# A change to a kernel

A Trainium2 kernel in raw Bass. Each change is traced through the code before it is run; then its result is given, and at the end why.

## The inputs

From the reference program:

~~~python
D_MODEL = 1024
BATCH = 1
SEQ = 1024
DEPTH = 2
D_PLE = 256
N_MIXERS = 2
GDN_HEADS = 8
GDN_DK = 128
GDN_DV = 128
GDN_CONV = 4
GDN_CHUNK = 64
GDN_QK = GDN_HEADS * GDN_DK
GDN_V = GDN_HEADS * GDN_DV
GDN_IN = 2 * GDN_QK + 2 * GDN_V + 2 * GDN_HEADS
FOX_HEADS = 16
FOX_DH = 64
FOX_BLOCK = 128
FOX_W = FOX_HEADS * FOX_DH
FOX_IN = 4 * FOX_W + FOX_HEADS
N_GDN = (DEPTH + 1) // 2
N_FOX = DEPTH // 2
DN_ALPHA = (2 * DEPTH) ** 0.25
DN_BETA = (8 * DEPTH) ** -0.25
LN_EPS = 1e-5
RMS_EPS = 1e-6
kernel_name = 'hybrid_gdn_fox_deepnorm_ple'
F32 = jnp.float32
_drawn_inputs = setup_inputs
def setup_inputs(seed: int = 0) -> dict:
    key = jax.random.key(seed)
    ks = jax.random.split(key, 20)
    nrm = jax.random.normal
    x = nrm(ks[0], (BATCH, SEQ, D_MODEL), F32)
    p = nrm(ks[1], (DEPTH, BATCH, SEQ, D_PLE), F32)
    ln_g = 1.0 + 0.02 * nrm(ks[2], (DEPTH, D_MODEL), F32)
    ln_b = 0.02 * nrm(ks[3], (DEPTH, D_MODEL), F32)
    ple_w_gate = nrm(ks[4], (DEPTH, D_MODEL, D_MODEL), F32) * D_MODEL ** -0.5
    ple_w_proj = nrm(ks[5], (DEPTH, D_PLE, D_MODEL), F32) * D_PLE ** -0.5
    gdn_w_in = nrm(ks[6], (N_GDN, D_MODEL, GDN_IN), F32) * D_MODEL ** -0.5
    gdn_conv_w = nrm(ks[7], (N_GDN, GDN_CONV, 2 * GDN_QK + GDN_V), F32) * GDN_CONV ** -0.5
    gdn_a_log = jnp.log(jax.random.uniform(ks[8], (N_GDN, GDN_HEADS), F32, 1.0, 16.0))
    dt = jnp.exp(jax.random.uniform(ks[9], (N_GDN, GDN_HEADS), F32, np.log(1e-3), np.log(1e-1)))
    gdn_dt_bias = dt + jnp.log(-jnp.expm1(-dt))
    gdn_norm_g = 1.0 + 0.02 * nrm(ks[10], (N_GDN, GDN_DV), F32)
    gdn_w_out = nrm(ks[11], (N_GDN, GDN_V, D_MODEL), F32) * (GDN_V ** -0.5) * DN_BETA
    fox_w_in = nrm(ks[12], (N_FOX, D_MODEL, FOX_IN), F32) * D_MODEL ** -0.5
    fox_b_f = jax.random.uniform(ks[13], (N_FOX, FOX_HEADS), F32, 1.0, 5.0)
    fox_q_norm_g = 1.0 + 0.02 * nrm(ks[14], (N_FOX, FOX_DH), F32)
    fox_k_norm_g = 1.0 + 0.02 * nrm(ks[15], (N_FOX, FOX_DH), F32)
    fox_w_out = nrm(ks[16], (N_FOX, FOX_W, D_MODEL), F32) * (FOX_W ** -0.5) * DN_BETA
    return {'x': x, 'p': p, 'ln_g': ln_g, 'ln_b': ln_b, 'ple_w_gate': ple_w_gate,
            'ple_w_proj': ple_w_proj, 'gdn_w_in': gdn_w_in, 'gdn_conv_w': gdn_conv_w,
            'gdn_a_log': gdn_a_log, 'gdn_dt_bias': gdn_dt_bias, 'gdn_norm_g': gdn_norm_g,
            'gdn_w_out': gdn_w_out, 'fox_w_in': fox_w_in, 'fox_b_f': fox_b_f,
            'fox_q_norm_g': fox_q_norm_g, 'fox_k_norm_g': fox_k_norm_g, 'fox_w_out': fox_w_out}
def setup_inputs(seed=0):
    import zlib
    import numpy as np
    out = dict(_drawn_inputs(seed))
    spreads = {}
    factors = {'gdn_norm_g': 8.0, 'fox_q_norm_g': 8.0, 'fox_k_norm_g': 8.0}
    for name, (base, spread) in spreads.items():
        noise = np.random.default_rng([zlib.crc32(name.encode()), seed]).standard_normal(out[name].shape)
        drawn = base * np.exp(spread * noise) if base else spread * noise
        out[name] = __import__('jax').numpy.asarray(drawn.astype(out[name].dtype))
    for name, factor in factors.items():
        out[name] = (out[name] * factor).astype(out[name].dtype)
    return out
~~~

## The kernel

This version passes the check below. Parts that the changes do not touch are left out, as marked.

~~~python
import numpy as np
from contextlib import ExitStack
import concourse.bass as bass
from concourse import mybir
F32 = mybir.dt.float32
F32R = mybir.dt.float32r
ALU = mybir.AluOpType
ACT = mybir.ActivationFunctionType
P = 128
D = 1024
T = 1024
KT = D // P
NT = T // P
HALF = 512
# ... lines 15 to 20 left out
ALPHA = float((2 * 2) ** 0.25)
# ... lines 22 to 32 left out
    def sem(self, name):
        self.semaphores.append(self.nc.alloc_semaphore(f"{self.name}_{name}"))
        return self.semaphores[-1]
# ... lines 36 to 41 left out
    def start(self, sp):
        for to, source in self.loads:
            sp.dma_start(to, source).then_inc(self.semaphore, 16)
    def arrive(self, engine):
        engine.wait_ge(self.semaphore, 16 * len(self.loads))
class Step:
    def __init__(self, engine, own):
        self.engine, self.own, self.value = engine, own, {}
    def __call__(self, instruction, signal=None, ends=True):
        if not ends:
            return
        sem = self.own if signal is None else signal
# ... lines 54 to 58 left out
        step(pool.affine_select(out=ap, in_=ap, compare_op=compare, fill=fill, base=base,
                                pattern=pattern, channel_multiplier=multiplier))
    step(pool.memset(c["ident"][:], 0.0))
    step(pool.affine_select(out=c["ident"][:], in_=c["ident"][:], compare_op=ALU.not_equal, fill=1.0, base=0,
                            pattern=[[-1, P]], channel_multiplier=1), ident_made)
    step(pool.memset(c["tri"][:], 1.0))
    step(pool.affine_select(out=c["tri"][:], in_=c["tri"][:], compare_op=ALU.is_ge, fill=0.0, base=0,
                            pattern=[[1, P]], channel_multiplier=-1), ident_made)
# ... lines 67 to 73 left out
    step(pool.affine_select(out=view, in_=view, compare_op=ALU.not_equal, fill=-1.0, base=-1,
                            pattern=[[-2, P // 2]], channel_multiplier=1))
# ... lines 76 to 84 left out
def warm_up(pe, c, bank, rounds=9):
    for _ in range(rounds):
        pe.matmul(bank[:, 0:P], c["ident"][:], c["tri"][:], start=True, stop=True)
# ... lines 88 to 110 left out
def half_rows(ring):
    return ring[:].rearrange("p b (half n) -> p (b half) n", half=2)
# ... lines 113 to 136 left out
PARTS = 8
# ... lines 138 to 141 left out
def delta_net(nc, c, ring, turned_input, after, xh, xl, gates, w_in, gate_bias, a_log_dram, conv_w, norm_g, g_rows_dram, weights, qkvz_space, o_t,
              w_out, residual):
    with Phase(nc, "gdn") as ph:
        sb, ps, sem = ph.sb, ph.ps, ph.sem
        w_raw = column_blocks(ring)
        w_hi, w_lo = (by_columns(w) for w in weights)
# ... lines 148 to 172 left out
        unit = [ps(f"unit{n}", [P, HALF]) for n in range(2)]
        w0, w1, w2 = ps("w0", [P, T]), ps("w1", [P, T]), ps("w2", [P, T])
        w_loaded = [sem(f"w_loaded{n}") for n in range(2)]
# ... lines 176 to 182 left out
        w_high, w_low = sem("w_high"), sem("w_low")
        unit_made, unit_taken, conv_made = sem("unit_made"), sem("unit_taken"), sem("conv_made")
# ... lines 185 to 193 left out
        y_product, y_made, x_product, x_made = sem("y_product"), sem("y_made"), sem("x_product"), sem("x_made")
# ... lines 195 to 203 left out
        out_loaded, old_loaded = [sem(f"out_loaded{n}") for n in range(3)], [sem(f"old_loaded{n}") for n in range(2)]
        out_high, out_low, o_high, o_low = sem("out_high"), sem("out_low"), sem("o_high"), sem("o_low")
        part_made, part_taken = sem("part_made"), sem("part_taken")
# ... lines 207 to 215 left out
        def part_steps():
            steps = [(n, k) for k in range(H - 1) for n in range(2)]
            return steps + [(n, k) for n in range(2, PARTS) for k in range(H - 1)]
# ... lines 219 to 331 left out
        def _(pe):
# ... lines 333 to 384 left out
            def part_work(s):
# ... lines 386 to 394 left out
                for n, k in steps:
# ... lines 396 to 406 left out
                    if k == H - 2:
                        mm.then_inc(part_made, 1)
# ... lines 409 to 417 left out
            def head_work(p, s):
# ... lines 419 to 447 left out
                if 0 <= level < LEVELS:
# ... lines 449 to 470 left out
                    if what == 1:
                        pe.wait_ge(y_made, LEVELS * p + level + 1)
# ... lines 473 to 528 left out
        def _(act):
            step = Step(act, act_step)
            def high_part(j):
                act.wait_ge(w_loaded[j % 2], 16 * (j // 2 + 1))
                if j >= 2:
                    act.wait_ge(unit_made, 2 * j - 2)
                step(act.activation(w_hi[:, j % 2], w_raw[:, j % 2], ACT.Copy), w_high)
            def take_unit(it, u):
                n, block_n, half = 8 * it + u, 3 * it + u // 2, u % 2
                act.wait_ge(unit_made, n + 1)
# ... lines 539 to 605 left out
            def out_work(s):
                if s in O_PARTS:
                    t = O_PARTS.index(s)
                    act.wait_ge(o_done, H - 1)
                    if t >= 2:
                        act.wait_ge(part_made, 2 * t - 2)
# ... lines 612 to 616 left out
            early, late = slice(0, KT // 2), slice(KT // 2, KT)
            for k in range(KT):
# ... lines 619 to 625 left out
                if k == 1:
                    act.wait_ge(w_loaded[0], 16)
# ... lines 628 to 685 left out
        def _(dve):
# ... lines 687 to 691 left out
            early, late = slice(0, KT // 2), slice(KT // 2, KT)
            for k in range(KT):
# ... lines 694 to 701 left out
                if k == 1:
                    dve.wait_ge(w_high, 1)
# ... lines 704 to 730 left out
            def convolve(it, u, part):
                kind, half = u // 2, u % 2
                if part == 1:
                    dve.wait_ge(unit_taken, 8 * it + u + 1)
# ... lines 735 to 823 left out
            def take_part(n):
                t, cols = n // 2, slice(n % 2 * HALF, (n % 2 + 1) * HALF)
                dve.wait_ge(part_made, n + 1)
                dve.wait_ge(old_loaded[t % 2], 16 * (t // 2 + 1))
                step(dve.scalar_tensor_tensor(qkvz_space[:, t, cols], old(t)[:, cols], ALPHA, unit[n % 2][:],
                                              ALU.mult, ALU.add), part_taken)
            for it in range(H + 1):
                for s in range(STEPS):
# ... lines 832 to 835 left out
                    if it == H and s in TAKE_PARTS and s > AT_O_SUMS:
                        take_part(TAKE_PARTS.index(s))
                    if it >= 1:
                        head_work(it - 1, s)
                    if it == H and s in TAKE_PARTS and s < AT_O_SUMS:
                        take_part(TAKE_PARTS.index(s))
# ... lines 842 to 848 stand in the diff
        OB = 3
        o_hi, o_lo = sb("o_hi", [P, OB, KT, P], F32R), sb("o_lo", [P, OB, KT, P], F32R)
        old = sb("old", [P, 2, D])
# ... lines 852 to 856 left out
        w_loaded = [sem(f"w_loaded{n}") for n in range(RAW)]
# ... lines 858 to 860 left out
        w_high, w_low, o_high, o_low = sem("w_high"), sem("w_low"), sem("o_high"), sem("o_low")
        y_made, mixed_made = sem("y_made"), sem("mixed_made")
        var_made, rstd_made, scaled, x_made = sem("var_made"), sem("rstd_made"), sem("scaled"), sem("x_made")
        eps_made, half_made = sem("eps_made"), sem("half_made")
# ... lines 865 to 878 stand in the diff
                t = whole[n]
# ... lines 880 to 896 stand in the diff
            sp.wait_ge(lead_low, 2)
            more.start(sp)
        @block.tensor
        def _(pe):
            def multiply(i, k, halves=(0, 1)):
                if i >= 4:
                    pe.wait_ge(mixed_made, i - 3)
                y = out[i % 4]
                for half in halves:
                    if k not in own_ks(turns[i], half):
                        continue
                    first = k == own_ks(turns[i], half)[0]
                    cols = slice(half * HALF, (half + 1) * HALF)
                    pe.matmul(y[:, cols], o_hi[:, i % OB, k, :], w_hi[:, k, cols], start=first, stop=False)
# ... lines 911 to 927 stand in the diff
                    for half in range(2):
                        for k in range(KT):
                            multiply(i, k, (half,))
                    break
                for k in range(KT):
                    multiply(i, k)
            pe.wait_ge(mixed_made, 5)
            warm_up(pe, c, out[0], 20 if parts else 12)
        def halves(i):
            t = turns[i]
            for n, ks in enumerate(pieces(i)):
                yield pieces_before(i) + n, ks, o[:, ks, t * P:(t + 1) * P]
        @block.scalar
        def _(act):
            step = Step(act, act_step)
            def o_part(t):
                if t >= OB:
# ... lines 945 to 962 stand in the diff
            for t in range(NT):
                if t and t + 2 < NT:
                    o_part(t + 2)
# ... lines 966 to 976 left out
        def _(dve):
            step = Step(dve, dve_step)
            step(dve.memset(eps[:], LN_EPS), eps_made)
            def o_part(t):
                for n, ks, src in halves(t):
# ... lines 982 to 997 stand in the diff
                if i and i + 2 < NT:
                    o_part(i + 2)
                if t in whole:
                    dve.wait_ge(x_loaded[whole.index(t) % 2], 16 * (whole.index(t) // 2 + 1))
                if i >= 2:
                    dve.wait_ge(x_made, i - 1)
                for half in range(2):
                    cols = slice(half * HALF, (half + 1) * HALF)
                    if half == 0 and i == NT - 1:
                        dve.wait_ge(half_made, 1)
# ... lines 1008 to 1014 stand in the diff
                                                       out[i % 4][:, cols], ALU.mult, ALU.add)
                    step(mix, mixed_made if half else None)
                    step(dve.bn_stats(stats[:, b, half], row))
                step(dve.bn_aggr(final[:, 0:2] if i == NT - 1 else moments[:, b], stats[:, b]), var_made)
# ... lines 1019 to 1027 left out
        def _(pool):
# ... lines 1029 to 1037 left out
def gated_embedding(nc, c, ring, ahead, after, x1, p_turned, w_gate, w_proj, out_dram, xh, xl, stored, final, ln_g, ln_b, spare, weights, more, name):
    KP = p_turned.shape[0] // P
    with Phase(nc, name) as ph:
        sb, ps, sem = ph.sb, ph.ps, ph.sem
        RAW, KW = 4, KP + KT
        w_raw = half_rows(ring)
        w_hi, w_lo = sb("w_hi", [P, KT, D], F32R), sb("w_lo", [P, KT, D], F32R)
# ... lines 1045 to 1054 left out
        w_loaded = [sem(f"w_loaded{n}") for n in range(RAW)]
        p_loaded = [sem(f"p_loaded{n}") for n in range(2)]
        act_step, dve_step = sem("act_step"), sem("dve_step")
        w_high, w_low = sem("w_high"), sem("w_low")
        flipped, high, low = sem("flipped"), sem("high"), sem("low")
        p_high, p_low = sem("p_high"), sem("p_low")
        half_made = sem("half_made")
# ... lines 1062 to 1072 left out
        pieces = two("x1", 0) + two("x1", 1) + two("x1", 2)
# ... lines 1074 to 1090 left out
        def _(sp):
            def load_w(n):
                k, cols = n // 2, slice(n % 2 * HALF, (n % 2 + 1) * HALF)
                sp.wait_ge(w_low, n - FIRST - RAW + 1)
                sp.dma_start(w_raw[:, n % RAW], w_gate[(k - KP) * P:(k - KP + 1) * P, cols]).then_inc(w_loaded[n % RAW], 16)
# ... lines 1096 to 1102 left out
            sp.dma_start(gain[:], ln_g.partition_broadcast(P)).then_inc(ln_loaded, 16)
            sp.dma_start(shift[:], ln_b.partition_broadcast(P)).then_inc(ln_loaded, 16)
            if after:
                sp.wait_ge(w_low, 2 * KW - FIRST)
                after.start(sp)
            for t in range(NT):
# ... lines 1109 to 1112 left out
                sp.dma_start(out_dram[t * P:(t + 1) * P, :], x1[:, t]).then_inc(stored, 16)
# ... lines 1114 to 1116 left out
        def _(pe):
# ... lines 1118 to 1132 left out
            def multiply(out, hi, lo, k, first, end, halves=(0, 1)):
                for half in halves:
                    cols = slice(half * HALF, (half + 1) * HALF)
                    own_hi, own_lo = part(k, cols)
                    pe.matmul(out[:, cols], hi, own_hi, start=first, stop=False)
                    pe.matmul(out[:, cols], hi, own_lo, start=False, stop=False)
                    mm = pe.matmul(out[:, cols], lo, own_hi, start=False, stop=end)
                return mm
# ... lines 1141 to 1147 left out
            def gates(t, k, halves=(0, 1)):
                if k == 0:
                    pe.wait_ge(low, order[("x1", t, 1)] + 1)
# ... lines 1151 to 1153 left out
                if k == KT - 1:
                    mm.then_inc(gate_made if 1 in halves else half_made, 1)
# ... lines 1156 to 1158 left out
            for k in range(KT):
                pe.wait_ge(w_low, 2 * (k + 1))
# ... lines 1161 to 1187 left out
        def _(act):
# ... lines 1189 to 1206 left out
            def sigmoid(t, half):
                if t == NT - 1 and half == 0:
                    act.wait_ge(half_made, 1)
# ... lines 1210 to 1215 left out
            def high_weights(k):
                for n in (2 * k, 2 * k + 1):
                    if n < FIRST + RAW:
                        more.arrive(act)
                    else:
                        act.wait_ge(w_loaded[n % RAW], 16 * (n // RAW - 1))
# ... lines 1222 to 1253 left out
        def _(dve):
            step = Step(dve, dve_step)
            def low_part(piece):
                n = order[piece]
                dve.wait_ge(high, n + 1)
                hi, lo = targets(piece)
# ... lines 1260 to 1270 left out
            def add(t, half):
                dve.wait_ge(proj_made, t + 1)
                cols = slice(half * HALF, (half + 1) * HALF)
# ... lines 1274 to 1282 left out
            def low_weights(k):
                for n in (2 * k, 2 * k + 1):
                    hi, lo = part(k, slice(n % 2 * HALF, (n % 2 + 1) * HALF))
                    dve.wait_ge(w_high, n - FIRST + 1)
# ... lines 1287 to 1318 left out
FH = 16
DH = 64
PAIRS = FH // 2
WIDTH = FH * DH
def fox_values(nc, c, ring, ahead, after, xh, xl, w_in, b_f, c_rows, values, gate_z, weights, x2_stored, spare):
    with Phase(nc, "fv") as ph:
        sb, ps, sem = ph.sb, ph.ps, ph.sem
        KH, NW, SLOTS, ROUNDS = KT // 2, HALF // 2, 4, 2 * KT
        row_raw = half_rows(ring)
        w_hi, w_lo = weights
# ... lines 1329 to 1342 left out
        rows = spare
        f_rows = gate_z[0:FH, NT - 1]
        bank = [ps(f"bank{n}", [P, HALF]) for n in range(8)]
        row_loaded = [sem(f"row_loaded{n}") for n in range(SLOTS)]
# ... lines 1347 to 1351 left out
        w_high, w_low, mixed = sem("w_high"), sem("w_low"), sem("mixed")
# ... lines 1353 to 1379 left out
        def tokens(i, k):
            if i in (M1, M2, M3):
                ks, cols = (k if i == M1 else KH + k), slice(HALF, T) if i == M3 else slice(0, HALF)
# ... lines 1383 to 1392 left out
        def _(sp):
# ... lines 1394 to 1396 left out
            def load_row(m):
                cols = slice(2 * WIDTH + m // KT * HALF, 2 * WIDTH + (m // KT + 1) * HALF)
                if m >= SLOTS + LEAD_ROWS:
                    sp.wait_ge(row_low, m - SLOTS - LEAD_ROWS + 1)
                sp.dma_start(row_raw[:, m % SLOTS], w_in[m % KT * P:(m % KT + 1) * P, cols]
                             ).then_inc(row_loaded[m % SLOTS], 16)
            def load_pair(at, h, k):
                sp.dma_start(pair[at], weights(h, 0, k)).then_inc(pair_loaded[at], 16)
            def load_corner(h):
                for n in range(2):
                    sp.dma_start(corner[n], weights(h, 1, 0, range(2 * n, 2 * n + 2))).then_inc(corner_loaded, 16)
            def load_extra(h):
                sp.dma_start(extra[:], weights(h, 1, 1)).then_inc(extra_loaded, 16)
# ... lines 1410 to 1421 left out
            for h in range(PANELS):
                sp.wait_ge(w_low, PRODUCTS * h + M5 + 1)
                sp.wait_ge(mixed, MIXES * h + 5)
                load_extra(h)
                if h + 1 < PANELS:
                    sp.wait_ge(w_low, PRODUCTS * h + M7 + 1)
# ... lines 1428 to 1430 left out
                    sp.wait_ge(w_low, PRODUCTS * h + M4 + 1)
                    load_extra(h + 1)
                    sp.wait_ge(w_low, PRODUCTS * h + M3 + 1)
                    load_pair(h % 2, h + 1, 1)
            sp.wait_ge(w_low, PRODUCTS * PANELS)
# ... lines 1436 to 1438 left out
            sp.dma_start(c_rows, rows[:]).then_inc(stored, 16)
            sp.wait_ge(stored, 16)
        @block.tensor
        def _(pe):
# ... lines 1443 to 1481 left out
            def product(h, i):
                b = (PRODUCTS * h + i) % 2
                pe.wait_ge(w_low, PRODUCTS * h + i + 1)
# ... lines 1485 to 1542 left out
        def _(act):
            step = Step(act, act_step)
            def high_row(m):
                if m >= SLOTS:
                    act.wait_ge(row_loaded[m % SLOTS], 16 * (m // SLOTS))
# ... lines 1548 to 1639 left out
        def _(dve):
# ... lines 1641 to 1645 left out
            def low(h, i):
                g = PRODUCTS * h + i
                dve.wait_ge(w_high, g + 1)
# ... lines 1649 to 1668 left out
            def quarter(k_half, t_half, ks):
                rows_, cols = slice(k_half * KH + ks.start, k_half * KH + ks.stop), slice(t_half * HALF, (t_half + 1) * HALF)
# ... lines 1671 to 1695 left out
            def add(h, i):
# ... lines 1697 to 1725 left out
            for half in range(2):
                dve.wait_ge(tile_high, half + 1)
                hi, lo = tile_part(half)
# ... lines 1729 to 1741 left out
            for h in range(PANELS):
                for i in range(PRODUCTS):
# ... lines 1744 to 1759 left out
                    if h == PANELS - 1 and i == M3:
                        dve.wait_ge(lead_high, 1)
                        step(dve.tensor_tensor(lead_lo[:, 0], column_blocks(ring)[:, 0], lead_hi[:, 0].bitcast(F32),
                                               ALU.subtract), lead_low)
                    if i >= M5:
                        add(h, i)
                    if h == 0 and i == M3:
                        gate_totals()
# ... lines 1768 to 1774 stand in the diff
        w_hi, w_lo = (by_columns(w) for w in weights)
        qk = sb("qk", [P, 2, 2, T])
# ... lines 1777 to 1782 left out
        unit = ps("unit", [P, HALF])
# ... lines 1784 to 1787 left out
        w_loaded = [sem(f"w_loaded{n}") for n in range(2)]
# ... lines 1789 to 1792 left out
        w_high, w_low, unit_made, unit_taken = sem("w_high"), sem("w_low"), sem("unit_made"), sem("unit_taken")
        squared, crossed = sem("squared"), sem("crossed")
        summed, roots, normed = sem("summed"), sem("roots"), sem("normed")
        masked, scored, topped, exped = sem("masked"), sem("scored"), sem("topped"), sem("exped")
# ... lines 1797 to 1803 stand in the diff
            return range(2 if row(e) >= NT // 2 else 1)
        def piece(e, side, by):
# ... lines 1806 to 1834 left out
        def _(sp):
            def load(j):
                if j > 2:
                    sp.wait_ge(w_low, j - 2)
                sp.dma_start(w_raw[:, j % 2], w_in[:, columns(j)].rearrange("(k p) n -> p k n", p=P)
                             ).then_inc(w_loaded[j % 2], 16)
# ... lines 1841 to 1850 left out
            for it in range(PAIRS):
                for kind in range(2):
                    if 2 * it + kind + 2 < 2 * PAIRS:
                        load(2 * it + kind + 2)
# ... lines 1855 to 1861 stand in the diff
            def low_part(j):
                pool.wait_ge(w_high, j)
                step(pool.tensor_tensor(w_lo[:, j % 2], w_raw[:, j % 2], w_hi[:, j % 2].bitcast(F32),
                                        ALU.subtract), w_low)
# ... lines 1866 to 1873 left out
            def cross(p, kind):
                if p:
                    pool.wait_ge(weighed, 4 * (p - 1) + 2 + kind)
                pool.wait_ge(w_low, min(2 * p + 2, 2 * PAIRS - 1))
                for head in (1, 0):
                    pool.wait_ge(unit_taken, 4 * p + 2 * kind + 2 - head)
# ... lines 1880 to 1891 stand in the diff
                        low_part(2 * it + 2)
                if it < PAIRS:
# ... lines 1894 to 1896 left out
        def _(pe):
            done = [0]
            def project(it, s):
                u, k = s // KT, s % KT
                n, j, half = 4 * it + u, 2 * it + u // 2, u % 2
                if k == 0:
                    if j:
                        pe.wait_ge(w_low, j)
                    if n > 4:
                        pe.wait_ge(unit_taken, n)
                out, ts = unit_bank(it, u), slice(half * HALF, (half + 1) * HALF)
                pe.matmul(out, w_hi[:, j % 2, k, :], xh[:, k, ts], start=(k == 0), stop=False)
                pe.matmul(out, w_hi[:, j % 2, k, :], xl[:, k, ts], start=False, stop=False)
                mm = pe.matmul(out, w_lo[:, j % 2, k, :], xh[:, k, ts], start=False, stop=(k == KT - 1))
                if k == KT - 1:
                    mm.then_inc(unit_made, 1)
            def fill(steps):
# ... lines 1914 to 1928 stand in the diff
                pe.wait_ge(squared, 2 * p + kind + 1)
                pe.wait_ge(crossed, 2 * p + kind + 1)
                for half in range(2):
                    for head in range(2):
                        own, rows = quarter(head, half), slice(half * DH, (half + 1) * DH)
# ... lines 1934 to 1936 left out
            def score(p, e):
# ... lines 1938 to 1943 left out
                for at in range(0, width, HALF):
                    end = min(width, at + HALF)
                    for head in range(2):
                        rows = slice(head * DH, (head + 1) * DH)
                        mm = pe.matmul(scores[head][:, at:end], qk[rows, p % 2, 0, i * P:(i + 1) * P],
                                       qk[rows, p % 2, 1, at:end], start=True, stop=True)
                        if end == width:
                            mm.then_inc(scored, 1)
# ... lines 1952 to 1963 left out
            def weigh(p, b):
                pe.wait_ge(flip_a, sides_before(p, NT - 2 * b))
                pe.wait_ge(flip_d, sides_before(p, NT - 2 * b))
                if b % 2 and 2 * p + (b == 1):
                    pe.wait_ge(gated, 2 * p + (b == 1))
                for j in range(2 * b + 2):
                    lo = P if j == 2 * b + 1 else 0
# ... lines 1971 to 2020 left out
        def _(act):
            step = Step(act, act_step)
            done = [0]
            def high_part(j):
                if j < 2:
                    ahead[1].arrive(act)
                else:
                    act.wait_ge(w_loaded[j % 2], 16 * (j // 2))
                if j >= 2:
                    act.wait_ge(unit_made, 2 * j - 2)
                step(act.activation(w_hi[:, j % 2], w_raw[:, j % 2], ACT.Copy), w_high)
            def take_unit(it, u):
                n = 4 * it + u
                act.wait_ge(unit_made, n + 1)
# ... lines 2035 to 2054 left out
            def exponent(p, e, head):
                n = 2 * NT * p + 2 * e + head
                act.wait_ge(topped, n + 1)
# ... lines 2058 to 2063 stand in the diff
                step(act.activation(to, source, ACT.Copy), flip_a)
            nc.scalar.preload_act_table_set("natural_log_exp_and_others")
            act.wait_ge(ready, 1)
            for it in range(PAIRS + 2):
# ... lines 2068 to 2071 left out
                if it > PAIRS:
                    break
                if p >= 0:
# ... lines 2075 to 2082 stand in the diff
                        fill(4)
                        if p >= 0:
# ... lines 2085 to 2090 stand in the diff
                        if e < NT - 1:
                            fill(1)
                        if p >= 0 and side == 0:
# ... lines 2094 to 2101 left out
        def _(dve):
            step = Step(dve, dve_step)
            def highest(p, e, head):
                n = 2 * NT * p + 2 * e + head
                dve.wait_ge(scored, n + 1)
# ... lines 2107 to 2112 left out
                step(dve.tensor_tensor_reduce(probs[:, n % 3, blocks(e)], scores[head][:, blocks(e)],
                                              decay[:, head, blocks(e)], 1.0, 3e38, ALU.add, ALU.min,
                                              top[:, n % 4:n % 4 + 1]), topped)
            def take_turned(p, e, side):
# ... lines 2117 to 2122 stand in the diff
                step(dve.reciprocal(share[:], total[:, p % 2, es]))
                dve.wait_ge(weighed, 4 * p + 1)
                step(dve.tensor_copy(wide.rearrange("p (e h d) -> p e h d", e=4, h=2),
# ... lines 2126 to 2135 left out
            for it in range(1, PAIRS + 2):
# ... lines 2137 to 2147 left out
                for e in range(NT):
# ... lines 2149 to 2152 left out
                        gate(p, 0)
                    highest(p, e, 1)
                    if e == 5:
# ... lines 2156 to 2161 stand in the diff
    x2 = nc.dram_tensor("x2_scratch", (T, D), F32, kind="Internal").ap()
    with ExitStack() as ctx:
        x2_stored = ctx.enter_context(nc.semaphore("x2_stored"))
        output_stored = ctx.enter_context(nc.semaphore("output_stored"))
        sb = lambda n, s, d=F32: ctx.enter_context(nc.sbuf_tensor(n, s, d))
        c = {n: sb(n, [P, P]) for n in ("ident", "tri", "ones")}
        part_hi, part_lo = sb("part_hi", [P, KT, T], F32R), sb("part_lo", [P, KT, T], F32R)
        x1 = sb("x1", [P, NT, D])
        ring = sb("ring", [P, 2, D])
        final = sb("final", [P, P])
        weights = sb("weights_hi", [P, 4, HALF], F32R), sb("weights_lo", [P, 4, HALF], F32R)
        gdn_in, fox_in = a["gdn_w_in"][0], a["fox_w_in"][0]
        def ahead(name, loads):
            return Ahead(ctx.enter_context(nc.semaphore(f"{name}_ahead")), loads)
        def columns(w, starts):
            return [(column_blocks(ring)[:, n], w[:, at:at + P].rearrange("(k p) n -> p k n", p=P))
# ... lines 2178 to 2184 stand in the diff
        to_gate = [ahead(f"g{n}", [(half_rows(ring)[:, m], a["ple_w_gate"][n][m // 2 * P:(m // 2 + 1) * P,
                                                                                 m % 2 * HALF:(m % 2 + 1) * HALF])
                                   for m in range(4)]) for n in range(2)]
        to_attention = [ahead(f"fa{n}", columns(fox_in, (0, WIDTH))[n:n + 1]) for n in range(2)]
        with ExitStack() as gdn:
            sb1 = lambda n, s, d=F32: gdn.enter_context(nc.sbuf_tensor(n, s, d))
            o_t = sb1("o_t", [P, H, T])
            with ExitStack() as masks:
# ... lines 2193 to 2196 left out
                c["upper_mask"] = sb2("upper_mask", [P, P // 4])
                gates = {n: sb2(f"gates_{n}", [P, NT, H]) for n in ("beta", "g", "neg_beta_eg", "k_decay", "last")}
# ... lines 2199 to 2205 stand in the diff
                        (part_hi, part_lo), weights, to_gate[0], "e0")
        with ExitStack() as fox:
# ... lines 2208 to 2215 stand in the diff
_INS = ["x", "p_t", "ln_g", "ln_b", "ple_w_gate", "ple_w_proj", "gdn_w_in", "gdn_conv_w", "gdn_a_log", "gdn_dt_bias",
        "gdn_norm_g", "gdn_w_out", "fox_w_in", "fox_b_f", "fox_q_norm_g", "fox_k_norm_g", "fox_w_out", "x_t"]
# ... lines 2218 to 2233 left out
~~~

## The check

Each version is built for the chip and then run in the instruction-level simulator with its race detector on. The run must end, and the outputs must be finite and agree with the reference within bounds. A version can fail by a data race, a semaphore race, a deadlock, NaN or inf, wrong values, a read of memory that it has not written, or a refusal by the build. The simulator fills memory that was never written with NaN and refuses most reads of bytes that still belong to an earlier tile. The race detector takes semaphore waits and drains, with what follows from them, as order. Queue order serves between TensorE's matmuls and transposes, except in the row-tile case below; on another engine it does not order a compute instruction's write after an earlier compute instruction's read, whatever the distance. It also counts as data races, when nothing orders them, two engines on one PSUM bank and 32-partition quadrant, reads included; two matmuls from different row tiles of one tiling mode into one bank and quadrant; and two Pool instructions in which different Q7 cores both read or both write the same 16 partitions, the cores being counted from each operand's start partition. A wait on an engine's compute instruction covers its earlier compute instructions. Most reads of SBUF or PSUM bytes last written under another tensor's name are refused, padding included.

## Change 1, to the kernel above

~~~diff
--- before.py
+++ after.py
@@ -842,7 +842,7 @@
                     u, part = s // 8 - 1, (s % 8 - 1) // 2
                     if it < H and 0 <= u < 6 and s % 2 == 1 and part:
                         convolve(it, u, part)
-def mixer_out(nc, c, ring, ahead, after, o, parts, residual, w_out, ln_g, ln_b, w_hi, w_lo, x1, final, weights, lead, more, name):
+def mixer_out(nc, c, ring, ahead, after, o, parts, turns, early, todo, residual, w_out, ln_g, ln_b, w_hi, w_lo, x1, final, weights, lead, more, name):
     with Phase(nc, name) as ph:
         sb, ps, sem = ph.sb, ph.ps, ph.sem
         RAW, w_raw = 4, half_rows(ring)
@@ -865,14 +865,15 @@
         lead_high, lead_low = sem("lead_high"), sem("lead_low")
         lead_hi, lead_lo = (by_rows(w) for w in weights)
         block = ph.enter_context(nc.Block())
-        turns = (0, 4, 1, 5, 2, 6, 3, 7) if parts else tuple(range(NT))
-        whole = [t for t in turns if 2 * t + 1 >= parts]
+        whole = [t for t in turns if not {(t, 0), (t, 1)} <= early]
         def pieces(i):
             return [slice(KT - 1, KT)] if turns[i] not in whole else [slice(0, 4), slice(4, KT)]
         def pieces_before(i):
             return sum(len(pieces(n)) for n in range(i))
         def own_ks(t, half):
-            return range(KT - 1, KT) if 2 * t + half < parts else range(KT)
+            return range(KT - 1, KT) if (t, half) in early else range(KT)
+        def slot(n):
+            return (n - len(todo)) % RAW
         @block.sync
         def _(sp):
             def load_x(n):
@@ -880,17 +881,17 @@
                 if n >= 2:
                     sp.wait_ge(mixed_made, turns.index(whole[n - 2]) + 1)
                 sp.dma_start(old[:, n % 2], residual[t * P:(t + 1) * P, :]).then_inc(x_loaded[n % 2], 16)
-            if not parts:
-                for n in range(RAW, 2 * KT):
-                    k, cols = n // 2, slice(n % 2 * HALF, (n % 2 + 1) * HALF)
+            for n, (k, half) in enumerate(todo):
+                if n >= RAW:
                     sp.wait_ge(w_low, n - RAW + 1)
-                    sp.dma_start(w_raw[:, n % RAW], w_out[k * P:(k + 1) * P, cols]).then_inc(w_loaded[n % RAW], 16)
+                    sp.dma_start(w_raw[:, slot(n)], w_out[k * P:(k + 1) * P, half * HALF:(half + 1) * HALF]
+                                 ).then_inc(w_loaded[slot(n)], 16)
             load_x(0)
             load_x(1)
             sp.dma_start(gain[:], ln_g.partition_broadcast(P)).then_inc(ln_loaded, 16)
             sp.dma_start(shift[:], ln_b.partition_broadcast(P)).then_inc(ln_loaded, 16)
             if not parts:
-                sp.wait_ge(w_low, 2 * KT)
+                sp.wait_ge(w_low, len(todo))
                 after.start(sp)
             for n in range(2, len(whole)):
                 load_x(n)
@@ -911,17 +912,20 @@
                     pe.matmul(y[:, cols], o_hi[:, i % OB, k, :], w_lo[:, k, cols], start=False, stop=False)
                     mm = pe.matmul(y[:, cols], o_lo[:, i % OB, k, :], w_hi[:, k, cols], start=False,
                                    stop=(k == KT - 1))
-                if k == KT - 1:
-                    mm.then_inc(y_made if half else half_made, 1)
+                if k == KT - 1 and half:
+                    mm.then_inc(y_made, 1)
+                elif k == KT - 1 and i == NT - 1:
+                    mm.then_inc(half_made, 1)
             warm_up(pe, c, out[3], 4 if parts else 9)
             if not parts:
-                pe.wait_ge(o_low, pieces_before(1))
-                for k in range(KT):
-                    pe.wait_ge(w_low, 2 * k + 2)
-                    multiply(0, k)
-                    if k == 0:
-                        pe.wait_ge(o_low, pieces_before(2))
-                    multiply(1, k)
+                for i in range(2):
+                    pe.wait_ge(o_low, pieces_before(i + 1))
+                    for k in range(KT - 1):
+                        multiply(i, k, (0,))
+                for n, (k, half) in enumerate(todo):
+                    pe.wait_ge(w_low, n + 1)
+                    multiply(0, k, (half,))
+                    multiply(1, k, (half,))
             for i in range(0 if parts else 2, NT):
                 pe.wait_ge(o_low, pieces_before(i + 1))
                 if i == NT - 1:
@@ -945,18 +949,14 @@
                     act.wait_ge(y_made, t - OB + 1)
                 for n, ks, src in halves(t):
                     step(act.activation(o_hi[:, t % OB, ks], src, ACT.Copy), o_high)
-            for k in range(KT):
-                if k < 2:
-                    o_part(k)
-                if parts:
-                    continue
-                if k < 2:
+            o_part(0)
+            o_part(1)
+            for n, (k, half) in enumerate(todo):
+                if n >= RAW:
+                    act.wait_ge(w_loaded[slot(n)], 16 * (n // RAW))
+                else:
                     ahead.arrive(act)
-                for n in (2 * k, 2 * k + 1):
-                    if n >= RAW:
-                        act.wait_ge(w_loaded[n % RAW], 16 * (n // RAW))
-                    cols = slice(n % 2 * HALF, (n % 2 + 1) * HALF)
-                    step(act.activation(w_hi[:, k, cols], w_raw[:, n % RAW], ACT.Copy), w_high)
+                step(act.activation(w_hi[:, k, half * HALF:(half + 1) * HALF], w_raw[:, slot(n)], ACT.Copy), w_high)
             o_part(2)
             act.wait_ge(eps_made, 1)
             nc.scalar.preload_act_table_set("natural_log_exp_and_others")
@@ -982,16 +982,13 @@
                     dve.wait_ge(o_high, n + 1)
                     step(dve.tensor_tensor(o_lo[:, t % OB, ks], src, o_hi[:, t % OB, ks].bitcast(F32),
                                            ALU.subtract), o_low)
-            for k in range(KT):
-                if k < 2:
-                    o_part(k)
-                if parts:
-                    continue
-                for n in (2 * k, 2 * k + 1):
-                    cols = slice(n % 2 * HALF, (n % 2 + 1) * HALF)
-                    dve.wait_ge(w_high, n + 1)
-                    step(dve.tensor_tensor(w_lo[:, k, cols], w_raw[:, n % RAW], w_hi[:, k, cols].bitcast(F32),
-                                           ALU.subtract), w_low)
+            o_part(0)
+            o_part(1)
+            for n, (k, half) in enumerate(todo):
+                cols = slice(half * HALF, (half + 1) * HALF)
+                dve.wait_ge(w_high, n + 1)
+                step(dve.tensor_tensor(w_lo[:, k, cols], w_raw[:, slot(n)], w_hi[:, k, cols].bitcast(F32),
+                                       ALU.subtract), w_low)
             o_part(2)
             for i, t in enumerate(turns):
                 b = i % 2
@@ -1008,7 +1005,7 @@
                     else:
                         dve.wait_ge(y_made, i + 1)
                     row = (x1[:, t] if i == NT - 1 else mixed[:, b])[:, cols]
-                    if 2 * t + half < parts:
+                    if (t, half) in early:
                         mix = dve.tensor_tensor(row, x1[:, t, cols], out[i % 4][:, cols], ALU.add)
                     else:
                         mix = dve.scalar_tensor_tensor(row, old[:, whole.index(t) % 2, cols], ALPHA,
@@ -1768,7 +1765,10 @@
 FILL = 32
 AHEAD_OF_SCORES = 6
 PIECES = 24
-def fox_attention(nc, c, ring, ahead, after, xh, xl, w_in, q_gain, k_gain, c_rows, values, gate_z, weights):
+MIX_EARLY = ((4, 0), (5, 0), (6, 0))
+MIX_FROM = (9, 16, 24)
+MIX_TODO = ((KT - 1, 0),) + tuple((k, 1) for k in range(KT))
+def fox_attention(nc, c, ring, ahead, after, xh, xl, w_in, q_gain, k_gain, c_rows, values, gate_z, weights, w_out, residual):
     with Phase(nc, "fa") as ph:
         sb, ps, sem = ph.sb, ph.ps, ph.sem
         w_raw = column_blocks(ring)
@@ -1797,7 +1797,18 @@
         flipped, flip_a, flip_d = sem("flipped"), sem("flip_a"), sem("flip_d")
         weighed, shared, spread_out, spread_used, gated = (
             sem("weighed"), sem("shared"), sem("spread_out"), sem("spread_used"), sem("gated"))
+        row_raw = half_rows(ring)
+        old = qk[:, 0].rearrange("p a (b n) -> p (a b) n", n=HALF)
+        row_loaded = [sem(f"row_loaded{n}") for n in range(4)]
+        old_loaded, part_row_high, part_row_low = sem("old_loaded"), sem("part_row_high"), sem("part_row_low")
+        part_tile_high, part_tile_low, part_made, part_taken = (
+            sem("part_tile_high"), sem("part_tile_low"), sem("part_made"), sem("part_taken"))
         block = ph.enter_context(nc.Block())
+        ROWS, TILES = PAIRS - 1, [t for t, _ in MIX_EARLY]
+        def part_steps():
+            return {first + k: (a, k) for a, first in enumerate(MIX_FROM) for k in range(ROWS)}
+        def part_tile(t):
+            return gate_z[:, 0:ROWS, t * P:(t + 1) * P]
         def row(e):
             return NT - 1 - e
         def sides(e):
@@ -1855,7 +1866,15 @@
                     for e in (range(3), range(3, NT))[kind]:
                         load_decay(it, e)
             sp.wait_ge(w_low, 2 * PAIRS - 1)
-            after.start(sp)
+            after[0].start(sp)
+            sp.wait_ge(scored, 2 * NT * (PAIRS - 1))
+            for a, t in enumerate(TILES):
+                sp.dma_start(old[:, a], residual[t * P:(t + 1) * P, 0:HALF]).then_inc(old_loaded, 16)
+            for k in range(4, ROWS):
+                sp.wait_ge(part_row_low, k - 3)
+                sp.dma_start(row_raw[:, k - 4], w_out[k * P:(k + 1) * P, 0:HALF]).then_inc(row_loaded[k - 4], 16)
+            sp.wait_ge(part_row_low, ROWS)
+            after[1].start(sp)
         @block.gpsimd
         def _(pool):
             step = Step(pool, pool_step)
@@ -1880,12 +1899,30 @@
                     own = heads_half(p, kind, head, 1 - head)
                     step(pool.tensor_tensor(squares[kind][quarter(head, 1 - head)], own, own, ALU.mult),
                          None if head else crossed)
+            def part_row(k):
+                pool.wait_ge(part_row_high, k + 1)
+                step(pool.tensor_tensor(xl[:, k, 0:HALF], row_raw[:, k % 4], xh[:, k, 0:HALF].bitcast(F32), ALU.subtract),
+                     part_row_low)
+            def part_low(a):
+                pool.wait_ge(part_tile_high, a + 1)
+                step(pool.tensor_tensor(w_lo[:, a % 2, 0:ROWS], part_tile(TILES[a]), w_hi[:, a % 2, 0:ROWS].bitcast(F32),
+                                        ALU.subtract), part_tile_low)
             step(pool.memset(eps[:], RMS_EPS), ready)
             for it in range(PAIRS + 1):
                 p = it - 1
                 for e in range(NT):
                     if p >= 0:
                         mask(p, e)
+                    if it == PAIRS and e == 0:
+                        part_low(0)
+                        for k in range(5):
+                            part_row(k)
+                    if it == PAIRS and e == 1:
+                        part_row(5)
+                        part_row(6)
+                        part_low(1)
+                    if it == PAIRS and e == 3:
+                        part_low(2)
                     if e == 0 and it < PAIRS:
                         low_part(2 * it + 1)
                     if e == 4 and it + 1 < PAIRS:
@@ -1914,15 +1951,26 @@
                 for _ in range(steps):
                     if done[0] < FILL * PAIRS:
                         project(done[0] // FILL, done[0] % FILL)
-                    elif done[0] == FILL * PAIRS:
-                        pe.wait_ge(unit_taken, 4 * PAIRS)
-                        keep_warm(3)
-                    else:
-                        keep_warm(2)
+                    elif done[0] - FILL * PAIRS in part_steps():
+                        part_product(*part_steps()[done[0] - FILL * PAIRS])
+                    elif done[0] < FILL * (PAIRS + 1) - 1:
+                        if done[0] == FILL * PAIRS:
+                            pe.wait_ge(unit_taken, 4 * PAIRS)
+                        warm_up(pe, c, unit, 2)
                     done[0] += 1
-            def keep_warm(rounds):
-                for n in range(rounds):
-                    pe.matmul(unit[:], w_hi[:, 0, 0, :], xh[:, 0, 0:HALF], start=True, stop=True)
+            def part_product(a, k):
+                if a == 0:
+                    pe.wait_ge(part_row_low, k + 1)
+                if k == 0:
+                    pe.wait_ge(part_tile_low, a + 1)
+                    if a:
+                        pe.wait_ge(part_taken, a)
+                hi, lo = w_hi[:, a % 2, k], w_lo[:, a % 2, k]
+                pe.matmul(unit[:], hi, xh[:, k, 0:HALF], start=(k == 0), stop=False)
+                pe.matmul(unit[:], hi, xl[:, k, 0:HALF], start=False, stop=False)
+                mm = pe.matmul(unit[:], lo, xh[:, k, 0:HALF], start=False, stop=(k == ROWS - 1))
+                if k == ROWS - 1:
+                    mm.then_inc(part_made, 1)
             def sum_squares(p, kind):
                 if p:
                     pe.wait_ge(topped, 2 * NT * p)
@@ -2058,6 +2106,19 @@
                 own = probs[:, n % 3, blocks(e)]
                 step(act.activation(own, own, ACT.Exp, bias=top[:, n % 4:n % 4 + 1], scale=-1.0,
                                     accum_out=total[:, p % 2, e, head:head + 1]), exped)
+            def part_row(k):
+                if k < 4:
+                    after[0].arrive(act)
+                else:
+                    act.wait_ge(row_loaded[k - 4], 16)
+                act.wait_ge(unit_made, 4 * PAIRS)
+                step(act.activation(xh[:, k, 0:HALF], row_raw[:, k % 4], ACT.Copy), part_row_high)
+            def part_high(a):
+                act.wait_ge(unit_made, 4 * PAIRS)
+                act.wait_ge(gated, 2 * (PAIRS - 1) - 1)
+                if a >= 2:
+                    act.wait_ge(part_made, a - 1)
+                step(act.activation(w_hi[:, a % 2, 0:ROWS], part_tile(TILES[a]), ACT.Copy), part_tile_high)
             def take_turned(p, e, side):
                 act.wait_ge(flipped, 2 * sides_before(p, e) + 2 * side + turn_order(e).index(0) + 1)
                 to, source = turned_to(e, side, 0)
@@ -2075,8 +2136,15 @@
                     square(p, 1)
                 fill(1)
                 if p >= 0:
+                    if it == PAIRS:
+                        part_high(0)
+                        part_row(0)
                     root(p, 0)
                     root(p, 1)
+                if it == PAIRS:
+                    for k in range(1, ROWS):
+                        part_row(k)
+                    part_high(1)
                 fill(AHEAD_OF_SCORES)
                 for e in range(NT):
                     if e == 0:
@@ -2085,6 +2153,8 @@
                             exponent(p, e, 0)
                             exponent(p, e, 1)
                         continue
+                    if it == PAIRS and e == 3:
+                        part_high(2)
                     for side in sides(e - 1):
                         if p >= 0:
                             take_turned(p, e - 1, side)
@@ -2117,6 +2187,11 @@
                 dve.wait_ge(flipped, 2 * sides_before(p, e) + 2 * side + turn_order(e).index(1) + 1)
                 to, source = turned_to(e, side, 1)
                 step(dve.tensor_copy(to, source), flip_d)
+            def take_part(a):
+                dve.wait_ge(old_loaded, 16 * len(TILES))
+                dve.wait_ge(part_made, a + 1)
+                step(dve.scalar_tensor_tensor(values[:, TILES[a], 0:HALF], old[:, a], ALPHA, unit[:], ALU.mult, ALU.add),
+                     part_taken)
             def shares(p, part):
                 es = slice(4 * part, 4 * part + 4)
                 dve.wait_ge(exped, 2 * NT * p + 8 * part + 8)
@@ -2156,6 +2231,8 @@
                         shares(p, 0)
                     if e:
                         take_turned(p, e - 1, len(sides(e - 1)) - 1)
+                    if it == PAIRS and e in (1, 3, 7):
+                        take_part((1, 3, 7).index(e))
 def build_program(nc, a, out):
     g_rows = nc.dram_tensor("g_rows_scratch", (NT * H, P), F32, kind="Internal").ap()
     c_rows = nc.dram_tensor("c_rows_scratch", (NT * FH, P), F32, kind="Internal").ap()
@@ -2178,7 +2255,11 @@
                     for n, at in enumerate(starts)]
         def rows(w):
             return [(ring[:, n], w[n * P:(n + 1) * P, :]) for n in range(2)]
-        to_mix = ahead("m1", rows(a["fox_w_out"][0]))
+        def halves(name, w, pieces, slot):
+            return ahead(name, [(half_rows(ring)[:, (slot + n) % 4], w[k * P:(k + 1) * P, half * HALF:(half + 1) * HALF])
+                                for n, (k, half) in enumerate(pieces)])
+        to_mix = [halves("m1", a["fox_w_out"][0], [(k, 0) for k in range(4)], 0),
+                  halves("m1_todo", a["fox_w_out"][0], MIX_TODO[0:4], -len(MIX_TODO))]
         to_ple = [ahead(f"e{n}", rows(a["ple_w_proj"][n])) for n in range(2)]
         to_values = ahead("fv", [(half_rows(ring)[:, n], fox_in[n * P:(n + 1) * P, 2 * WIDTH:2 * WIDTH + HALF])
                                  for n in range(4)])
@@ -2199,7 +2280,8 @@
                 delta_net(nc, c, ring, a["x_t"], to_ple[0], part_hi, part_lo, gates, gdn_in, a["gdn_dt_bias"][0],
                           a["gdn_a_log"][0], a["gdn_conv_w"][0], a["gdn_norm_g"][0], g_rows, weights,
                           x1, o_t, a["gdn_w_out"][0], a["x"][0])
-            mixer_out(nc, c, ring, None, None, o_t, PARTS, a["x"][0], a["gdn_w_out"][0], a["ln_g"][0], a["ln_b"][0],
+            mixer_out(nc, c, ring, None, None, o_t, PARTS, (0, 4, 1, 5, 2, 6, 3, 7),
+                      {(n // 2, n % 2) for n in range(PARTS)}, (), a["x"][0], a["gdn_w_out"][0], a["ln_g"][0], a["ln_b"][0],
                       part_hi, part_lo, x1, final, weights, to_ple[0], to_gate[0], "m0")
         gated_embedding(nc, c, ring, to_ple[0], to_values, x1, a["p_t"][0, 0], a["ple_w_gate"][0], a["ple_w_proj"][0],
                         x2, part_hi, part_lo, x2_stored, final, a["ln_g"][0], a["ln_b"][0],
@@ -2208,8 +2290,8 @@
             gate_z = fox.enter_context(nc.sbuf_tensor("gate_z", [P, NT, WIDTH], F32))
             fox_values(nc, c, ring, to_values, to_attention, part_hi, part_lo, fox_in, a["fox_b_f"][0], c_rows, x1, gate_z, weights, x2_stored, final)
             fox_attention(nc, c, ring, to_attention, to_mix, part_hi, part_lo, fox_in, a["fox_q_norm_g"][0],
-                          a["fox_k_norm_g"][0], c_rows, x1, gate_z, weights)
-            mixer_out(nc, c, ring, to_mix, to_ple[1], gate_z, 0, x2, a["fox_w_out"][0], a["ln_g"][1], a["ln_b"][1],
+                          a["fox_k_norm_g"][0], c_rows, x1, gate_z, weights, a["fox_w_out"][0], x2)
+            mixer_out(nc, c, ring, to_mix[1], to_ple[1], gate_z, 0, (0, 1, 4, 2, 5, 3, 6, 7), set(MIX_EARLY), MIX_TODO, x2, a["fox_w_out"][0], a["ln_g"][1], a["ln_b"][1],
                       part_hi, part_lo, x1, final, weights, to_ple[1], to_gate[1], "m1")
         gated_embedding(nc, c, ring, to_ple[1], None, x1, a["p_t"][1, 0], a["ple_w_gate"][1], a["ple_w_proj"][1], out[0], None, None,
                         output_stored, final, a["ln_g"][1], a["ln_b"][1], (part_hi, part_lo), weights, to_gate[1], "e1")
~~~

### Trace

1. Hunks in order.
- `mixer_out`: takes `turns`, `early`, `todo`; `own_ks` uses `early`; new `slot(n)`. SP, PE, ACT and DVE walk `todo` (semaphores `w_loaded`, `w_high`, `w_low`); `half_made` is now raised only for `i == NT - 1`.
- `fox_attention`: constants `MIX_EARLY`, `MIX_FROM`, `MIX_TODO`; `old` aliases `qk[:, 0]`; new row, tile and part semaphores.
- SP: two `after` groups, residual loads, rows 4 to 6.
- Pool: `part_row` and `part_low`, writing `xl` and `w_lo`.
- PE: `keep_warm` is replaced by `warm_up` on `unit`, and `part_product` also uses `unit`.
- ACT: `part_row` and `part_high`, writing `xh` and `w_hi`.
- DVE: `take_part` reads `unit` and writes `values`.
- Build: `to_mix` becomes a pair; the call arguments change.

2. Do the slots in `mixer_out` agree? `len(MIX_TODO)` is 9. `slot(0)=(0-9)%4=3`, then 0, 1, 2, 3 and so on; `slot(8)=3`. `halves(..., -len(MIX_TODO))` puts pieces 0 to 3 in slots 3, 0, 1, 2, which matches. Piece 4 waits `w_low` 1 and loads slot 3; ACT waits `w_loaded[3]` 16. Piece 8 waits `w_low` 5 and ACT waits 32. DVE reads a slot only after `w_high`, so `w_low` covers ACT's read too. `after.start` waits 9. Closed.

3. Are products complete? Tiles 0 and 1 take half 0, k=0..6, before any `w_low` wait, from weights that attention left in `part_hi` and `part_lo` under those same tensor names. Then `todo` supplies (7,0) and (0..7,1). Each half of 512 fp32 has its own bank, with `start` at k=0. `y_made` fires after (7,1), which follows (7,0) in TensorE order. For tile 4, half 0, `own_ks` is only k=7, so `start` and `stop` both fall there, and DVE adds `x1[:, 4, 0:512]`. For the first mixer the set has tiles 0 to 3 in both halves, giving the old `whole`; `todo` is empty and `ahead` is not touched. With `i == NT - 1`, the split halves raise `half_made` and then `y_made`. Sound.

4. Is the ring free for the early rows? SP waits `w_low` 15, the last panel's low part, before starting rows 0 to 3 in slots 0 to 3. Row 4 waits `part_row_low` 1, row 6 waits 3. ACT waits a separate `row_loaded` for each. The second group starts after `part_row_low` 7. No wait is met by a foreign increment.

5. May ACT overwrite `xh`, and Pool `xl`? `act.wait_ge(unit_made, 4 * PAIRS)` is 32, the last projection, and `keep_warm`, the later reader of `xh`, is gone. Pool waits `part_row_high`, so it inherits that. `w_hi` slots 0 and 1 are covered the same way; Pool's reads of them precede the `w_low` that PE awaited. For a=2, slot 0 is reused after `part_made` 1, behind PE's `part_tile_low` 1. Closed.

6. Is `gate_z` ready? `gated` 13 is twelve gates for pairs 0 to 5 plus the first for pair 6. `weigh` waits `2p` at b=3 and `2p+1` at b=1, so the first gate of a pair covers the upper tiles. TILES 4, 5, 6 are among these, and `ROWS` is 7, pairs 0 to 6. The count fits exactly.

7. Is `old` safe? `qk[:, 0]` serves even pairs; pair 7 uses index 1. SP waits `scored` 112, all scores of pairs 0 to 6. The three loads raise `old_loaded` to 48, and DVE waits 48. `values[:, t, 0:512]` holds pairs 0 to 3, which pair 7 no longer reads, and `part_made` follows earlier PE reads. `scalar_tensor_tensor` has one PSUM input. Legal.

8. Is there a cycle? Pool at e=0 does rows 0 to 4 after `mask(7,0)`; ACT's rows 4, 5, 6 need `part_row_low` 1, 2, 3, all available before `mask(7,1)`. ACT does `part_row(0)` before the roots and the rest after. PE's k=5 needs `part_row_low` 6, which may stand behind mask 1 and so behind the first score; `AHEAD_OF_SCORES` is 6 and part steps begin at 9. The PE main loop is left out, so the placement cannot be completed. No cycle is visible.

9. Who guards `unit` after each part? Steps 9..15 are a=0, 16..22 a=1, 24..30 a=2. Step 16 waits `part_taken` 1, step 24 waits 2. Step 31: 287 is not below 287, so nothing is written. Step 23 is 279, below 287: `warm_up(pe, c, unit, 2)` writes `unit[:, 0:128]` with no printed wait of its own on `part_taken` 2. Can it overtake `take_part(1)`?

10. `take_part(1)` is on DVE at e=3, ahead of `highest(7,4,·)` and `take_turned` for e=3. PE's `weigh(7,2)` waits `flip_d` for all sides before e=4, the last of them issued after `take_part(1)`. Exponents of e=4 depend on `topped`, also after it. If step 23 follows either in PE's loop, the read is ordered; a wait on DVE covers its earlier instructions. About eight of 32 steps remain at 23, consistent with being past that point, but the lines that place `fill` are left out. Open rather than proven.

11. Steps 0 to 8 warm `unit` after `unit_taken` 32, and a=0 follows on the same engine with `start`. `ident` and `tri` are program-wide and written. New memory is only an alias, so space does not grow.

12. The riskiest access is the step 23 write of `unit`; the later DVE progress that PE needs at e=4 is the likely closing order, through `flip_d` or `topped`. Everything else closes on printed waits. The forecast is a pass, with a PSUM data race at step 23 as the main alternative.

Verdict before the run: it passes the check (chance of passing: 62 in 100).

### Result

The version failed with a data race.

~~~text
PsumBankConflict: PSUM bank conflict (core 0): DVE READ(fa_unit) and the earlier PE WRITE(fa_unit) both use PSUM bank 0, partitions 0-31, and nothing orders them: the earlier instruction is PE instruction #7610 and engine DVE is only synchronized with PE instructions through #7608.
Prior Instruction I-15315 :  PE Matmult out=[dt.float32@fa_unit_set:[[512, 128], [1, 128]]] in=[dt.float32@tri_set:[[128, 128], [1, 128]], dt.float32@ident_set:[[128, 128], [1, 128]]] start_tensor_calc=True stop_tensor_calc=True tile_size=(128, 128) tile_position=(0, 0) 
Current Instruction I-17619 : DVE TensorScalarPtr wait:S[fa_part_made]>=2 out=[dt.float32@x1_set+5120:[[8192, 128], [1, 512]]] in=[dt.float32@fa_qk_set+512:[[4096, 128], [1, 512]], 1.4142135623730951, dt.float32@fa_unit_set:[[512, 128], [1, 512]]] op0=AluOpType.mult reverse0=False op1=AluOpType.add reverse1=False apply_transpose=False is_tensor_scalar_addr=False is_scalar_tensor_tensor=True is_tensor_tensor_scan=False negate_second_output=False  update:S[fa_part_taken]++1
~~~

## Trying a fix

Step 9 found it. DVE's `part_made` >= 2 read is `take_part(1)`; its order ends at PE #7608, and #7610 is the second matmul of fill step 23's `warm_up`. That gap step must leave `unit` alone; a new wait could block PE earlier.

~~~diff
--- before.py
+++ after.py
@@ -1954,5 +1954,5 @@
                     elif done[0] - FILL * PAIRS in part_steps():
                         part_product(*part_steps()[done[0] - FILL * PAIRS])
-                    elif done[0] < FILL * (PAIRS + 1) - 1:
+                    elif done[0] < FILL * PAIRS + MIX_FROM[0]:
                         if done[0] == FILL * PAIRS:
                             pe.wait_ge(unit_taken, 4 * PAIRS)
~~~

Only steps 0 to 8 now warm `unit`; steps 23 and 31 write nothing, while `done[0]` still counts them. Every later write of `unit` in `fill` is then a product, and those of a=1 and a=2 start behind `part_taken` 1 and 2. No wait or count changes, so no new deadlock can come in. The remaining risk is a second race, hidden so far, in the left-out lines or in `mixer_out`. A pass is likely. Chance of passing: 83 in 100.

The patched version passed the check.

The pass confirms that, with step 23 writing nothing, no race or deadlock remains that the check finds; the patched version was not run on a chip. The patch cures the fault and gives up only the warm-up at step 23. "must leave `unit` alone" is too strong: a wait for `part_taken` 2 before that write would also order it. That such a wait "could block PE earlier" was a guess at left-out lines, and was not tried.

## Why change 1 failed

The rule comes from the message, and the Trainium skill's page on PSUM states it too: two engines may not use one bank and quadrant unordered. In the unchanged kernel `keep_warm` also wrote `unit`, but only after `unit_taken` had reached `4 * PAIRS`, with no later printed reader.

Results on a chip could be wrong: that page gives wrong reads and error 1004 on collision, and the write can also replace the sum before it is read. No chip run was made.

The trace in hindsight. Step 9 reached the fault and asked the right question. Step 10 then looked for order in DVE progress through `flip_d` and `topped`, and called "about eight of 32 steps remain" consistent with being past that point. A number of remaining steps says nothing about a wait between steps 22 and 23. Step 12 promoted this to "the likely closing order", although step 10 had left it open. Its "Everything else closes on printed waits" also overstated step 8, which could not complete the placement of PE's steps.

The printed code showed no order there: `take_part(1)` cannot begin before step 22 signals, step 23 is the next value of `done[0]`, and the only printed wait on its result is `pe.wait_ge(part_taken, a)` at step 24. The PE lines that call `fill` are left out, so it is the message that shows no other wait closes the gap. Step 11 cleared the warm-up of steps 0 to 8, and its order from `unit_taken` 32 does not reach step 23.

To carry over. When idle-time filler matmuls share a PSUM bank with accumulation groups, list every step number that falls between groups or after the last one, and require that each filler write there is ordered after the reader of the preceding group, or leave it out.
